# A change to a kernel

A Trainium2 kernel in Tile. Each change is traced through the code before it is run; then its result is given, and at the end why.

## The inputs

From the reference program:

~~~python
D_MODEL = 1024
BATCH = 1
SEQ = 256
DEPTH = 2
CTX_LEN = 256
GRID_W = 64
N_EVEN = (DEPTH + 1) // 2
N_ODD = DEPTH // 2
ALPHA = (2.0 * DEPTH) ** 0.25
BETA = (8.0 * DEPTH) ** -0.25
N_MOD = 9
D_FF = 2816
LN_EPS = 1e-6
D_FOURIER = D_MODEL // 2
FOURIER_GROUPS = 8
D_HYENA = D_MODEL // 2
HY_ORDER = 2
HY_SHORT = 3
HY_EMB = 33
HY_HID = 64
HY_FAST_DECAY = 0.3
HY_SLOW_DECAY = 1.5
HY_TARGET = 1e-2
EV_IN = D_FOURIER + (HY_ORDER + 1) * D_HYENA
CHUNK = 64
GLA_HEADS = 4
GLA_DK = D_MODEL // 16
GLA_DV = D_MODEL // 8
GLA_RANK = 16
GLA_TAU = 16.0
D_GLA = GLA_HEADS * GLA_DV
HG_HEADS = 4
HG_D = 128
D_HG = HG_HEADS * HG_D
OD_SIZES = (GLA_HEADS * GLA_DK, GLA_HEADS * GLA_DK, D_GLA, D_GLA, GLA_RANK, GLA_RANK,
            D_HG, D_HG, D_HG, D_HG, D_HG)
OD_IN = sum(OD_SIZES)
kernel_name = 'hybrid_fourier_hyena_gla_hgrn2_prefix_dit'
_drawn_inputs = setup_inputs
def setup_inputs(seed: int = 0) -> dict:
    key = jax.random.key(seed)
    ks = iter(jax.random.split(key, 28))
    D = D_MODEL
    def nrm(shape, scale):
        return jax.random.normal(next(ks), shape, jnp.float32) * scale
    return {
        'x': nrm((BATCH, SEQ, D), 1.0),
        'c': nrm((BATCH, D), 1.0),
        'ctx': nrm((BATCH, CTX_LEN, D), 1.0),
        'c_ctx': nrm((D,), 1.0),
        'mod_w': nrm((DEPTH, D, N_MOD * D), D ** -0.5),
        'mod_b': nrm((DEPTH, N_MOD * D), 0.02),
        'ffn_w_in': nrm((DEPTH, 2, D, 2 * D_FF), D ** -0.5),
        'ffn_w_out': nrm((DEPTH, 2, D_FF, D), D_FF ** -0.5 * BETA),
        'ln_g': 1.0 + nrm((DEPTH, 3, D), 0.02),
        'ln_b': nrm((DEPTH, 3, D), 0.02),
        'ev_w_in': nrm((N_EVEN, D, EV_IN), D ** -0.5),
        'ev_w_out': nrm((N_EVEN, D_FOURIER + D_HYENA, D), (D_FOURIER + D_HYENA) ** -0.5 * BETA),
        'hy_conv_w': nrm((N_EVEN, HY_SHORT, 3 * D_HYENA), HY_SHORT ** -0.5),
        'hy_conv_b': nrm((N_EVEN, 3 * D_HYENA), 0.02),
        'hy_w1': nrm((N_EVEN, HY_EMB, HY_HID), HY_EMB ** -0.5),
        'hy_b1': nrm((N_EVEN, HY_HID), 0.02),
        'hy_w2': nrm((N_EVEN, HY_HID, HY_HID), HY_HID ** -0.5),
        'hy_b2': nrm((N_EVEN, HY_HID), 0.02),
        'hy_w3': nrm((N_EVEN, HY_HID, 2 * HY_ORDER * D_HYENA), HY_HID ** -0.5),
        'hy_freq': 1.0 + nrm((N_EVEN, HY_HID), 0.02),
        'hy_skip': nrm((N_EVEN, HY_ORDER, D_HYENA), 1.0),
        'od_w_in': nrm((N_ODD, D, OD_IN), D ** -0.5),
        'od_w_out': nrm((N_ODD, D_GLA + D_HG, D), (D_GLA + D_HG) ** -0.5 * BETA),
        'gla_a_up': nrm((N_ODD, 2, GLA_RANK, GLA_HEADS * GLA_DK), GLA_RANK ** -0.5),
        'gla_a_b': nrm((N_ODD, 2, GLA_HEADS * GLA_DK), 0.02),
        'gla_norm_g': 1.0 + nrm((N_ODD, GLA_DV), 0.02),
        'hg_lb': nrm((DEPTH, D_HG), 0.1),
        'hg_norm_g': 1.0 + nrm((N_ODD, HG_D), 0.02),
    }
def setup_inputs(seed=0):
    import zlib
    import numpy as np
    out = dict(_drawn_inputs(seed))
    spreads = {}
    factors = {'ctx': 2.955,
     'hy_conv_b': 6.292,
     'hy_b1': 8.0,
     'hy_b2': 8.0,
     'hy_freq': 8.0,
     'gla_a_b': 8.0,
     'gla_norm_g': 8.0,
     'hg_lb': 5.137,
     'hg_norm_g': 8.0}
    for name, (base, spread) in spreads.items():
        noise = np.random.default_rng([zlib.crc32(name.encode()), seed]).standard_normal(out[name].shape)
        drawn = base * np.exp(spread * noise) if base else spread * noise
        out[name] = jnp.asarray(drawn.astype(out[name].dtype))
    for name, factor in factors.items():
        out[name] = (out[name] * factor).astype(out[name].dtype)
    return out
~~~

## The kernel

This version passes the check below. Parts that the changes do not touch are left out, as marked.

~~~python
from contextlib import ExitStack
import numpy as np
import concourse.bass as bass
import concourse.tile as tile
from concourse import mybir
from concourse._compat import with_exitstack
F32 = mybir.dt.float32
F32R = mybir.dt.float32r
I32 = mybir.dt.int32
AF = mybir.ActivationFunctionType
ALU = mybir.AluOpType
PSUM = bass.MemoryType.PSUM
DRAM = bass.MemoryType.DRAM
P = 128
D = 1024
KD = D // P
L = 256
NT = 4
T = 512
FF = 2816
KF = FF // P
ALPHA = 4.0 ** 0.25
EPS = 1e-6
# ... lines 24 to 30 left out
    ((0, 0), (0, 1)), ((0, 2), (0, 5)), ((0, 3), (0, 4)), ((0, 6), (0, 7)), ((0, 8), (1, 2)),
    ((1, 0), (1, 1)), ((1, 3), (1, 4)), ((1, 5), (1, 8)), ((1, 6), (1, 7)),
]
# ... lines 34 to 69 stand in the diff
def kernel_body(ctx: ExitStack, tc: tile.TileContext, a, out, stop=None):
    nc = tc.nc
# ... lines 72 to 78 stand in the diff
    ctx.enter_context(tc.manual_schedule())
    count = [0]
    def S(shape, dt=F32, name="s"):
        count[0] += 1
        return sp.tile(shape, dt, tag="s", name=f"{name}{count[0]}")
    def H(shape, dt=F32, name="h"):
        count[0] += 1
        return tp.tile(shape, dt, tag="h", name=f"{name}{count[0]}", bufs=5)
    def Q(shape, name="q", dt=F32):
        count[0] += 1
        return tp.tile(shape, dt, tag="q", name=f"{name}{count[0]}", bufs=24)
# ... lines 90 to 97 stand in the diff
            while bg:
                try:
                    next(bg[0])
                    break
                except StopIteration:
                    bg.pop(0)
    def flush():
        while bg:
            step()
    def run(*gens):
        for g in gens:
            for _ in g:
                pass
    def chain(*gens):
        for g in gens:
            yield from g
    def zipped(*gens):
        gens = list(gens)
        while gens:
            for g in list(gens):
                try:
                    next(g)
# ... lines 120 to 127 stand in the diff
    cc = cp.tile([P, 8, 2], F32, name="cc")
    gate_d = dp.tile([6, 2, D], F32, name="gate_d")
    kf_d = dp.tile([2, 2, P, 2, 512], F32, name="kf_d")
    def split(dst_hi, dst_lo, src, lo_eng=None):
        act.copy(dst_hi, src)
        (lo_eng or dve).tensor_tensor(dst_lo, src, dst_hi.bitcast(F32), op=ALU.subtract)
    def rpow(dst, var, eps, scale=1.0):
        n = var.shape[-1]
        t = Q([P, n], name="rp")
        dve.tensor_scalar(t, var, scale, eps, op0=ALU.mult, op1=ALU.add)
        gp.tensor_tensor(dst, t, mhalf.to_broadcast([P, n]), op=ALU.pow)
# ... lines 139 to 147 stand in the diff
        for k in range(KD):
            for i in range(2):
                w = ms.get()
                for h in range(2):
                    j = 2 * i + h
                    pe.matmul(pm[32 * j:32 * j + 32, :], lhsT=cst[:, k, :], rhs=w[:, 512 * h:512 * h + 512],
                              start=(k == 0), stop=(k == KD - 1), tile_position=(0, 32 * j))
                yield
        rr = H([P, 512], name="modr")
        dve.tensor_tensor(rr, pm, bias, op=ALU.add)
        yield
        pt = PS("pt")
        for b in range(4):
            pe.matmul(pt[:, 8 * b:8 * b + 8], lhsT=rr[:, P * b:P * b + P], rhs=sel, start=True, stop=True)
        ptv = pt[:, 0:32].rearrange("p (b j s) -> p b j s", b=4, j=4)
        for i, (l, m) in enumerate(ROUNDS[r]):
            if m in COL_OF:
                add = 1.0 if m in (1, 4, 7) else 0.0
                for s in range(2):
                    dve.tensor_scalar_add(modc[:, l, COL_OF[m], s, :].rearrange("p (j b) -> p j b", j=2),
                                          ptv[:, :, 2 * i:2 * i + 2, s].rearrange("p b j -> p j b"), add)
            else:
                for h in range(2):
                    j = 2 * i + h
                    gp.dma_start(out=gate_d[GATE_ROW[l, m], :, 512 * h:512 * h + 512], in_=rr[32 * j:32 * j + 2, :])
        yield
    X = {}
    hT = {}
    def bcast(src, name):
        t = S([P, D], name=name)
        gp.dma_start(out=t, in_=src.to_broadcast([P, D]))
        return t
    def load_ln(l, n, gate, streams=2):
        g = bcast(a["ln_g"][l, n:n + 1, :], "lng")
        b = bcast(a["ln_b"][l, n:n + 1, :], "lnb")
        gates = [bcast(gate_d[gate, s:s + 1, :], "gate") for s in range(streams)]
        return g, b, gates
    def stats(src):
        st = Q([P, 2, 6], name="st")
        for h in range(2):
            dve.bn_stats(st[:, h, :], src[:, 512 * h:512 * h + 512])
# ... lines 189 to 195 stand in the diff
        yield
        dve.scalar_tensor_tensor(z, X[t], ax, z, op0=ALU.mult, op1=ALU.add)
        yield
        mv = stats(z)
# ... lines 200 to 244 stand in the diff
        pe.matmul(o, lhsT=wl, rhs=xh, start=False, stop=stop)
    def fm_unit(o):
# ... lines 247 to 316 stand in the diff
    def sin_layer(dst, pin, bias, freq):
# ... lines 318 to 386 stand in the diff
                        w = m[:, :, tt, P * ft:P * ft + P]
# ... lines 388 to 401 stand in the diff
        cf, sf = load_split(a["dft_cos"], "cf"), load_split(a["dft_sin"], "sf")
        def conv_group(i0):
            res = []
            for i in range(4):
                if i % 2 == 0:
                    pair = S([P, 2, 2, L], name="cv")
                pu = PS("pu")
                fm_unit(pu)
                step(1)
# ... lines 411 to 413 left out
                act.activation(u, pv, AF.Identity, bias=w[:, 3:4], scale=w[:, 1:2])
# ... lines 415 to 418 left out
        def tok_major(cv, done):
            for t in range(NT):
                pt = PS("pt")
# ... lines 422 to 425 left out
        z, x1, x2 = {}, {}, {}
# ... lines 427 to 429 left out
        def done_x(x):
            def done(t, pt):
                if t % 2 == 0:
                    x[t // 2] = S([P, 2, 512], name="xg")
                act.copy(x[t // 2][:, t % 2], pt)
# ... lines 435 to 490 left out
        gp.dma_start(out=fm_, in_=a["four_f"])
        cl, sl = S([P, 2, L], name="cl"), S([P, 2, L], name="sl")
        gp.dma_start(out=cl, in_=a["four_c"])
        gp.dma_start(out=sl, in_=a["four_s"])
        aT = []
        def a_tile():
            pa = PS("pa")
            fm_unit(pa)
            step(1)
            if len(aT) % 2 == 0:
                aT_.append(S([P, 2, T], name="aT"))
            t = aT_[-1][:, len(aT) % 2]
            act.copy(t, pa)
            aT.append(t)
        aT_ = []
        inverse(0, ys[0], x1, done_z)
        bg.append(tok_major(cv, done_x(x2)))
        a_tile()
        inverse(1, ys[1], x1, done_z)
        a_tile()
        kf = load_k(1)
# ... lines 512 to 519 stand in the diff
            pu = PS("pU")
            for f in range(4):
                pe.matmul(pu[:, P * f:P * f + P], lhsT=aT[f][:, P * t:P * t + P], rhs=fm_, start=True, stop=True)
            if t % 2 == 0:
                up = S([P, 2, 512], name="U")
            u = up[:, t % 2]
            act.copy(u[:, 0:264].rearrange("p (f c) -> p f c", f=4), pu.rearrange("p (f c) -> p f c", f=4)[:, :, 0:66])
# ... lines 527 to 535 stand in the diff
                for tt in range(2):
                    pe.matmul(pp[:, 0:264], lhsT=cl[:, tt, P * lt:P * lt + P], rhs=U[2 * s + tt][:, 0:264],
                              start=tt == 0, stop=tt == 1)
                for tt in range(2):
                    pe.matmul(pq[:, 0:248], lhsT=sl[:, tt, P * lt:P * lt + P], rhs=U[2 * s + tt][:, 264:512],
                              start=tt == 0, stop=tt == 1)
                if lt == 0:
                    yp = S([P, 2, 512], name="yf")
                q = H([P, 8, 31], name="qs")
# ... lines 545 to 548 left out
                dve.tensor_tensor(y[:, :, 2:33], pv[:, :, 2:33], q, op=ALU.subtract)
                dve.tensor_tensor(y[:, :, 33:64], pv[:, :, 2:33], q, op=ALU.add)
                yf[2 * s + lt] = yp[:, lt]
        def to_yt(src, k0):
            for f in range(4):
                pt = PS("pt")
                for t in range(NT):
                    pe.transpose(pt[:, P * t:P * t + P], src[t][:, P * f:P * f + P], ident)
                split(yt[k0 + f][:, 0], yt[k0 + f][:, 1], pt)
                yield
        def done_z2(t, r):
            if t % 2 == 0:
                z2["p"] = S([P, 2, 512], name="z2")
            z2[t] = z2["p"][:, t % 2]
            gp.tensor_copy(z2[t], r)
        fourier(0)
        inverse(0, ys[0], x2, done_z2)
        fourier(1)
# ... lines 567 to 573 stand in the diff
        gp.dma_start(out=b, in_=a["hg_lb"])
        mx = Q([P, 4], name="mx")
        dve.tensor_tensor(mx, b[:, 0], b[:, 1], op=ALU.max)
        e = Q([P, 2, 4], name="le")
        for i in range(2):
            dve.tensor_tensor(e[:, i], b[:, i], mx, op=ALU.subtract)
        act.activation(e, e, AF.Exp)
        sm = Q([P, 4], name="sm")
        dve.tensor_tensor(sm, e[:, 0], e[:, 1], op=ALU.add)
        dve.reciprocal(sm, sm)
        for i in range(2):
            dve.tensor_tensor(e[:, i], e[:, i], sm, op=ALU.mult)
        lb = Q([P, 4], name="lbv")
        dve.tensor_tensor(lb, e[:, 0], e[:, 1], op=ALU.add)
# ... lines 588 to 593 stand in the diff
        for n in range(4):
# ... lines 595 to 601 stand in the diff
        gp.dma_start(out=ab_c, in_=a["gla_a_b"])
        aup = H([32, 2, 256], name="aup")
        gp.dma_start(out=aup, in_=a["gla_up"])
        reset = []
        for d in range(2):
            t = S([P, 2 * T], name="reset")
            gp.dma_start(out=t, in_=a["scan_reset"][d:d + 1, :].to_broadcast([P, 2 * T]))
            reset.append(t)
        masks = H([P, 2, P], I32, name="masks")
        gp.dma_start(out=masks, in_=a["masks"])
# ... lines 612 to 615 left out
        F = [[None] * 3, [None] * 3]
        K = [[None] * 3, [None] * 3]
        G = [[None] * 3, [None] * 3]
        q = [None] * 3
        for d in range(2):
            for i in range(4):
                j = 1 + i // 2
                pf = PS("pf")
# ... lines 624 to 628 left out
                ff, kk = F[d][j][:, i % 2], K[d][j][:, i % 2]
# ... lines 630 to 650 left out
        def fm_lat(scale=None):
            o = PS("ql")
            hi, lo = ws.get()
# ... lines 654 to 669 left out
        ab = H([32, T], name="ab")
# ... lines 671 to 722 left out
        def operands(d, j):
            g, kt, qt = G[d][j], K[d][j], q[j]
            c0, c1 = (0, 1) if d == 0 else (1, 0)
# ... lines 726 to 738 left out
            def last(t, f, c):
# ... lines 740 to 746 left out
            m2 = H([P, 2, 64], name="m2")
# ... lines 748 to 771 left out
            pt, pb = PS("pt"), PS("pb")
# ... lines 773 to 803 left out
        def attend(j, tt):
# ... lines 805 to 809 left out
            for n, f, r, hd in lst:
                for d in range(2):
                    qk, xx = QK[d, j], XX[d, j]
                    for c in (d, 1 - d):
                        kk = (qk if c == d else xx)[r, 1, f, P * tt:P * tt + P]
# ... lines 815 to 843 left out
        def tm_group(tiles):
            y = {t: PS("tm") for t in tiles}
            for kp in range(4):
                wh, wl = ws.get()
# ... lines 848 to 879 left out
        bg.extend([operands(0, 0), operands(1, 0), attend(0, 0), attend(0, 1)])
        y = tm_group((0, 1))
        gn, hn = H([P, P], name="gn"), H([P, P], name="hn")
        gp.dma_start(out=gn, in_=a["gla_norm_g"].to_broadcast([P, P]))
        gp.dma_start(out=hn, in_=a["hg_norm_g"].to_broadcast([P, P]))
# ... lines 885 to 889 left out
        for t in range(2):
            act.copy(gg[:, t], y[t])
# ... lines 892 to 899 stand in the diff
        dve.tensor_tensor(OH, OH, gq, op=ALU.mult)
        def hd4(t):
            return t.rearrange("p (h v) -> p h v", h=4)
        def norm_heads(o, tt, g):
            sq = H([P, 512], name="sq")
            act.activation(sq, o[:, tt], AF.Square)
            ss = Q([P, 4], name="ss")
            dve.tensor_reduce(ss, hd4(sq), axis=mybir.AxisListType.X, op=ALU.add)
            r = Q([P, 4], name="rr")
            rpow(r, ss, EPS, 1.0 / P)
            yield
            for h in range(4):
                c = slice(P * h, P * h + P)
                dve.scalar_tensor_tensor(o[:, tt, c], o[:, tt, c], r[:, h:h + 1], g, op0=ALU.mult, op1=ALU.mult)
            if o is OG:
# ... lines 915 to 923 stand in the diff
                for tt in range(2):
                    pe.transpose(pt[:, P * tt:P * tt + P], o[:, tt, P * f:P * f + P], ident)
                yh, yl = yt[k0 + f][:, 0], yt[k0 + f][:, 1]
                if k0:
                    act.copy(raster(yh), scan_view(pt[:, 0:L]))
# ... lines 929 to 941 stand in the diff
            y = [PS("ya"), PS("yb")]
            for kp in range(4):
                wh, wl = ws.get()
                for t in range(2):
                    for kk in range(2):
                        k = 2 * kp + kk
                        c = slice(512 * kk, 512 * kk + 512)
                        x = hT[k][:, :, P * t:P * t + P]
                        mm3(y[t], x[:, 0], x[:, 1], wh[:, c], wl[:, c], k == 0, k == KD - 1)
                step(1)
            return y
        def transposed(c, t, n, h):
            yield
            pt = PS("pt")
# ... lines 956 to 958 left out
            for f in range(0, n, 2):
                b = hs[2 * c + f // 2]
                src = pt[:, P * f:P * f + 256].rearrange("p (k t) -> p k t", k=2)
                hi, lo = b[:, :, 0, P * t:P * t + P], b[:, :, 1, P * t:P * t + P]
                split(hi, lo, src)
            yield
        def gated(c, pa, pu, n):
            for f in range(0, n, 2):
                hs[2 * c + f // 2] = S([P, 2, 2, L], F32R, name="hl")
            for t in range(2):
                h = H([P, 512], name="ht")
                act.activation(h[:, 0:P * n], pa[t], AF.Silu)
                dve.tensor_tensor(h[:, 0:P * n], h[:, 0:P * n], pu[t], op=ALU.mult)
                bg.append(transposed(c, t, n, h))
# ... lines 973 to 978 left out
        flush()
        def lhs(k, t):
# ... lines 981 to 1002 stand in the diff
            dve.tensor_tensor(o, hT[k][:, 0].bitcast(F32), hT[k][:, 1].bitcast(F32), op=ALU.add)
            sy.dma_start(out=out[k], in_=o)
    def dump_X():
# ... lines 1006 to 1068 stand in the diff
    o = {}
    o["x"] = np.concatenate([i["x"][0], i["ctx"][0]], 0)
    o["c_cols"] = np.stack([i["c"][0], i["c_ctx"]], -1).reshape(8, P, 2).transpose(1, 0, 2)
    o["mod_w"] = i["mod_w"]
    mb = i["mod_b"].reshape(2, 9, 2, 512)
    mod_bias = np.zeros((9, P, 512), f32)
    for r, ms in enumerate(ROUNDS):
        for n, (l, m) in enumerate(ms):
# ... lines 1077 to 1080 left out
    sel = np.zeros((P, 8), f32)
# ... lines 1082 to 1103 left out
    win = np.exp(-t * deltas[None]).astype(f32).reshape(2, P, 512)
    o["hy_win"] = win.transpose(1, 0, 2)
    winb = win[0].copy()
    winb[0] = 0
# ... lines 1108 to 1162 left out
~~~

## The check

Each version is built for the chip and then run in the instruction-level simulator with its race detector on. The run must end, and the outputs must be finite and agree with the reference within bounds. A version can fail by a data race, a semaphore race, a deadlock, NaN or inf, wrong values, a read of memory that it has not written, or a refusal by the build. The simulator fills memory that was never written with NaN and refuses most reads of bytes that still belong to an earlier tile. Tile gives a tile its slot at its first write; tiles of one tag take their slots in the order in which the code first writes them, while other ready work may be reordered; a deadlock over slots is found when the kernel is built.

## Change 1, to the kernel above

~~~diff
--- before.py
+++ after.py
@@ -34,36 +34,45 @@
 GATE_ROW = {(0, 2): 0, (0, 5): 1, (0, 8): 2, (1, 2): 3, (1, 5): 4, (1, 8): 5}
 COL_OF = {0: 0, 1: 1, 3: 2, 4: 3, 6: 4, 7: 5}
 class Stream:
-    def __init__(self, nc, pool, tag, bufs, ahead_load, ahead_split):
-        self.nc, self.pool, self.tag, self.bufs = nc, pool, tag, bufs
+    def __init__(self, nc, pool, tag, bufs, spare, ahead_load, ahead_split):
+        self.nc, self.pool, self.tag, self.bufs, self.spare = nc, pool, tag, bufs, spare
         self.units = []
         self.raw, self.split = {}, {}
         self.n_load = self.n_split = self.pos = 0
         self.ahead_load, self.ahead_split = ahead_load, ahead_split
-    def add(self, src, split=True):
-        self.units.append((src, split))
+    def add(self, src, split=True, spare=False):
+        self.units.append((src, split, spare))
     def load_to(self, i):
         while self.n_load <= min(i, len(self.units) - 1):
-            i_ = self.n_load
-            w = self.pool.tile([P, 1024], F32, tag=self.tag, name=f"{self.tag}{i_}", bufs=self.bufs)
-            self.nc.sync.dma_start(out=w, in_=self.units[i_][0])
-            self.raw[i_] = w
+            j = self.n_load
+            src, split, spare = self.units[j]
+            if self.bufs is None:
+                w = self.spare([P, 1024], F32, self.tag)
+            else:
+                w = self.pool.tile([P, 1024], F32, tag=self.tag, name=f"{self.tag}{j}", bufs=self.bufs)
+            self.nc.sync.dma_start(out=w, in_=src)
+            self.raw[j] = w
             self.n_load += 1
-    def pump(self, i):
-        while self.n_split <= min(i + self.ahead_split, len(self.units) - 1):
+    def split_to(self, i):
+        while self.n_split <= min(i, len(self.units) - 1):
             j = self.n_split
             self.load_to(j + self.ahead_load)
-            if self.units[j][1]:
+            src, split, spare = self.units[j]
+            if split:
                 w = self.raw.pop(j)
-                hi = self.pool.tile([P, 1024], F32R, tag="whi", name=f"whi{j}")
-                lo = self.pool.tile([P, 1024], F32R, tag="wlo", name=f"wlo{j}")
+                if spare:
+                    hi, lo = self.spare([P, 1024], F32R, "hi"), self.spare([P, 1024], F32R, "lo")
+                else:
+                    hi = self.pool.tile([P, 1024], F32R, tag="whi", name=f"whi{j}")
+                    lo = self.pool.tile([P, 1024], F32R, tag="wlo", name=f"wlo{j}")
                 self.nc.scalar.copy(hi, w)
                 self.nc.vector.tensor_tensor(lo, w, hi.bitcast(F32), op=ALU.subtract)
                 self.split[j] = (hi, lo)
             self.n_split += 1
-    def get(self):
+    def get(self, limit=1 << 30):
         i = self.pos
-        self.pump(i)
+        self.split_to(max(i, min(i + self.ahead_split, limit - 1)))
+        self.load_to(self.n_split - 1 + self.ahead_load)
         self.pos += 1
         return self.split.pop(i) if self.units[i][1] else self.raw.pop(i)
 @with_exitstack
@@ -72,7 +81,8 @@
     pe, act, dve, gp, sy = nc.tensor, nc.scalar, nc.vector, nc.gpsimd, nc.sync
     cp = ctx.enter_context(tc.tile_pool(name="cp", bufs=1))
     wp = ctx.enter_context(tc.tile_pool(name="wp", bufs=3))
-    sp = ctx.enter_context(tc.tile_pool(name="sp", bufs=36))
+    sp = ctx.enter_context(tc.tile_pool(name="sp", bufs=31))
+    hp = ctx.enter_context(tc.tile_pool(name="hp", bufs=1))
     tp = ctx.enter_context(tc.tile_pool(name="tp", bufs=4))
     ps = ctx.enter_context(tc.tile_pool(name="ps", bufs=8, space=PSUM))
     dp = ctx.enter_context(tc.tile_pool(name="dp", bufs=1, space=DRAM))
@@ -90,8 +100,8 @@
     def PS(name="ps"):
         count[0] += 1
         return ps.tile([P, 512], F32, tag="ps", name=f"{name}{count[0]}")
-    ws = Stream(nc, wp, "raw", 3, 2, 2)
-    ms = Stream(nc, wp, "mraw", 3, 2, 0)
+    ws = Stream(nc, wp, "raw", 3, S, 2, 2)
+    ms = Stream(nc, wp, "mraw", None, S, 2, 0)
     bg = []
     def step(n=1):
         for _ in range(n):
@@ -120,8 +130,24 @@
                 except StopIteration:
                     gens.remove(g)
             yield
+    def paced(g, n):
+        while True:
+            for _ in range(n):
+                try:
+                    next(g)
+                except StopIteration:
+                    return
+            yield
+    def finish(last, r):
+        gens = [chain(*bg), *last]
+        bg.clear()
+        if r is not None:
+            ms.load_to(len(ms.units) - 1)
+            gens.append(paced(mod_round(r, True), 2))
+        run(zipped(*gens))
     ident = cp.tile([P, P], F32, name="ident")
     sel = cp.tile([P, 8], F32, name="sel")
+    ones = cp.tile([P, P], F32, name="ones")
     mhalf = cp.tile([P, 1], F32, name="mhalf")
     modc = cp.tile([P, 2, 6, 2, 8], F32, name="modc")
     cst = cp.tile([P, 8, 32], F32, name="cst")
@@ -139,9 +165,13 @@
     def queue_mod(r):
         for k in range(KD):
             for l, m in ROUNDS[r]:
-                ms.add(a["mod_w"][l, P * k:P * k + P, D * m:D * m + D], split=False)
-    def mod_round(r):
+                ms.add(a["mod_w"][l, P * k:P * k + P, D * m:D * m + D], False)
+    def mod_prefetch(r, n):
         queue_mod(r)
+        ms.load_to(ms.pos + n - 1)
+    def mod_round(r, queued=False):
+        if not queued:
+            queue_mod(r)
         bias = H([P, 512], name="modb")
         gp.dma_start(out=bias, in_=a["mod_bias"][r])
         pm = PS("pm")
@@ -189,7 +219,7 @@
         mv = Q([P, 2], name="mv")
         dve.bn_aggr(mv, st)
         return mv
-    def post_ln(t, y, gate, g, b, ax, eps):
+    def post_ln(t, y, gate, g, b, ax, eps, pool=False):
         z = S([P, D], name="z")
         for h in range(2):
             dve.tensor_tensor(z[:, 512 * h:512 * h + 512], y[h], gate[:, 512 * h:512 * h + 512], op=ALU.mult)
@@ -200,45 +230,67 @@
         rstd = Q([P, 1], name="rstd")
         rpow(rstd, mv[:, 1:2], eps)
         yield
-        dve.scalar_tensor_tensor(z, z, mv[:, 0:1], g, op0=ALU.subtract, op1=ALU.mult)
-        yield
         x1 = S([P, D], name="x")
-        dve.scalar_tensor_tensor(x1, z, rstd, b, op0=ALU.mult, op1=ALU.add)
+        if pool:
+            nb = Q([P, 1], name="nb")
+            dve.scalar_tensor_tensor(nb, mv[:, 0:1], -1.0, rstd, op0=ALU.mult, op1=ALU.mult)
+            act.activation(z, z, AF.Identity, bias=nb, scale=rstd)
+            yield
+            gp.tensor_tensor(z, z, g, op=ALU.mult)
+            yield
+            gp.tensor_tensor(x1, z, b, op=ALU.add)
+        else:
+            dve.scalar_tensor_tensor(z, z, mv[:, 0:1], g, op0=ALU.subtract, op1=ALU.mult)
+            yield
+            dve.scalar_tensor_tensor(x1, z, rstd, b, op0=ALU.mult, op1=ALU.add)
         X[t] = x1
         yield
     def norm(t, store):
         mv = stats(X[t])
+        yield
         rstd = Q([P, 1], name="rstd")
         rpow(rstd, mv[:, 1:2], EPS)
         yield
         nb = Q([P, 1], name="nb")
         dve.scalar_tensor_tensor(nb, mv[:, 0:1], -1.0, rstd, op0=ALU.mult, op1=ALU.mult)
         xn = S([P, D], name="xn")
-        act.activation(xn, X[t], AF.Identity, bias=nb, scale=rstd)
+        for h in range(2):
+            c = slice(512 * h, 512 * h + 512)
+            act.activation(xn[:, c], X[t][:, c], AF.Identity, bias=nb, scale=rstd)
         store[t] = xn
         yield
     def new_hT():
+        t = hp.tile([P, KD, 2, T], F32R, tag="hT", name=f"hT{count[0]}")
         for k in range(KD):
-            hT[k] = S([P, 2, T], F32R, name="hT")
-    def to_hT(s, store, l, m, perm=None):
-        for kp in range(4):
-            pt = PS("ptr")
-            for kk in range(2):
-                for t in range(2):
-                    k = 2 * kp + kk
-                    pe.transpose(pt[:, 256 * kk + P * t:256 * kk + P * t + P], store[2 * s + t][:, P * k:P * k + P], ident)
-            hm = H([P, 2, L], name="hm")
-            for kk in range(2):
-                k = 2 * kp + kk
-                dve.tensor_scalar(hm[:, kk, :], pt[:, 256 * kk:256 * kk + 256],
-                                  modc[:, l, COL_OF[m + 1], s, k:k + 1], modc[:, l, COL_OF[m], s, k:k + 1],
-                                  op0=ALU.mult, op1=ALU.add)
-                split(hT[k][:, 0, L * s:L * s + L], hT[k][:, 1, L * s:L * s + L], hm[:, kk, :])
-                if perm is not None:
-                    hv = hm[:, kk, :].rearrange("p (r w) -> p w r", r=4)
-                    split(perm[k][:, 0, :].rearrange("p (w r) -> p w r", r=4),
-                          perm[k][:, 1, :].rearrange("p (w r) -> p w r", r=4), hv, gp)
-            yield
+            hT[k] = t[:, k]
+        hT["all"] = t
+    def to_hT(t, g, xn, l, m):
+        s = t // 2
+        pt = PS("ptr")
+        for i in range(4):
+            pe.transpose(pt[:, P * i:P * i + P], xn[:, P * (4 * g + i):P * (4 * g + i) + P], ident)
+        yield
+        hm = H([P, 4, P], name="hm")
+        for i in range(4):
+            k = 4 * g + i
+            sc, sh = modc[:, l, COL_OF[m + 1], s, k:k + 1], modc[:, l, COL_OF[m], s, k:k + 1]
+            if (t + g) % 2:
+                dve.tensor_scalar(hm[:, i], pt[:, P * i:P * i + P], sc, sh, op0=ALU.mult, op1=ALU.add)
+            else:
+                act.activation(hm[:, i], pt[:, P * i:P * i + P], AF.Identity, bias=sh, scale=sc)
+        yield
+        dst = hT["all"][:, 4 * g:4 * g + 4, :, P * t:P * t + P]
+        split(dst[:, :, 0], dst[:, :, 1], hm, gp if (t + g) % 2 else dve)
+        yield
+    def close(t, y, gate, g, b, ax, eps, nxt, pool=False):
+        yield from post_ln(t, y, gate, g, b, ax, eps, pool)
+        if nxt is None:
+            return
+        xn = {}
+        yield from norm(t, xn)
+        if "all" not in hT:
+            new_hT()
+        yield from zipped(to_hT(t, 0, xn[t], *nxt), to_hT(t, 1, xn[t], *nxt))
     def mm3(o, wh, wl, xh, xl, start, stop):
         pe.matmul(o, lhsT=wh, rhs=xh, start=start, stop=False)
         pe.matmul(o, lhsT=wh, rhs=xl, start=False, stop=False)
@@ -247,70 +299,92 @@
         hi, lo = ws.get()
         for k in range(KD):
             mm3(o, hi[:, P * k:P * k + P], lo[:, P * k:P * k + P], hT[k][:, 0, :], hT[k][:, 1, :], k == 0, k == KD - 1)
-    def tok_out(lhs, nk, tiles, fill=None):
+    def tok_mm(y, w, lhs, k, t, nk):
+        hh, hl = lhs(k, t)
+        for h in range(2):
+            c = slice(512 * h, 512 * h + 512)
+            mm3(y[h], hh, hl, w[0][:, c], w[1][:, c], k == 0, k == nk - 1)
+    def tok_out(lhs, nk, tiles, fill=None, tail=0, done=None):
         y = {t: (PS("y"), PS("y")) for t in tiles}
-        for k in range(nk):
-            wh, wl = ws.get()
+        for k in range(nk - tail):
+            w = ws.get()
             for t in tiles:
-                hh, hl = lhs(k, t)
-                for h in range(2):
-                    c = slice(512 * h, 512 * h + 512)
-                    mm3(y[t][h], hh, hl, wh[:, c], wl[:, c], k == 0, k == nk - 1)
+                tok_mm(y[t], w, lhs, k, t, nk)
             if fill:
                 fill(k)
+        held = {}
+        last = ws.pos + tail
+        limit = 1 << 30 if all(u[2] for u in ws.units[ws.pos:last]) else last
+        for t in tiles:
+            for k in range(nk - tail, nk):
+                if k not in held:
+                    held[k] = ws.get(limit)
+                tok_mm(y[t], held[k], lhs, k, t, nk)
+                if fill:
+                    fill(k)
+            if done:
+                done(t, y[t])
         return y
+    TAIL = 6
     def queue_ffn(l, i):
         for f in range(KF):
             for au in range(2):
                 ws.add(a["ffn_in"][l, i, f, au])
-        for _ in range(2):
+        for s in range(2):
             for k in range(KF):
-                ws.add(a["ffn_out"][l, i, P * k:P * k + P, :])
+                ws.add(a["ffn_out"][l, i, P * k:P * k + P, :], True, s == 1 and k >= KF - TAIL)
     def ffn(l, i):
-        hs = []
+        hs = [{}, {}]
         for f in range(KF):
+            if f % 2 == 0:
+                for s in range(2):
+                    hs[s][f // 2] = S([P, 2, 2, L], F32R, name="hh")
             pa, pu = PS("pa"), PS("pu")
             fm_unit(pa)
-            step(1)
+            step(2)
             fm_unit(pu)
-            step(1)
+            step(2)
             sa = H([P, T], name="sa")
             act.activation(sa, pa, AF.Silu)
             dve.tensor_tensor(sa, sa, pu, op=ALU.mult)
-            h = S([P, 2, T], F32R, name="hh")
-            split(h[:, 0], h[:, 1], sa, gp)
-            hs.append(h)
+            for s in range(2):
+                h = hs[s][f // 2][:, f % 2]
+                split(h[:, 0], h[:, 1], sa[:, L * s:L * s + L], gp)
         flush()
         return hs
-    def ffn_close(l, i, hs, l2, m2, perm=None):
-        g, b, gates = load_ln(l, 2 * i, GATE_ROW[l, 8 if i else 2])
-        store = {}
+    def ffn_close(l, i, hs, nxt, r=None):
+        ln = [None]
         def lhs(k, t):
-            return hs[k][:, 0, P * t:P * t + P], hs[k][:, 1, P * t:P * t + P]
-        def close(s, y):
-            for t in (2 * s, 2 * s + 1):
-                yield from post_ln(t, y[t], gates[s], g, b, 2 * ALPHA, 4 * EPS)
-                yield from norm(t, store)
-            yield
-            yield
-            if s == 0:
-                new_hT()
-            yield from to_hT(s, store, l2, m2, perm if s == 0 else None)
-        y = tok_out(lhs, KF, (0, 1))
-        bg.append(close(0, y))
-        step(1)
+            h = hs[t // 2][k // 2][:, k % 2]
+            c = slice(P * (t % 2), P * (t % 2) + P)
+            return h[:, 0, c], h[:, 1, c]
         def fill(k):
-            if k < KF - 1:
-                step(1)
-            if k == 8:
-                pass
-        y = tok_out(lhs, KF, (2, 3), lambda k: step(1))
+            if k == KF - 4:
+                ln[0] = load_ln(l, 2 * i, GATE_ROW[l, 8 if i else 2])
+        def closing(t, y):
+            g, b, gates = ln[0]
+            return close(t, y, gates[t // 2], g, b, 2 * ALPHA, 4 * EPS, nxt)
+        y = tok_out(lhs, KF, (0, 1), fill)
+        hT.clear()
+        bg.append(zipped(closing(0, y[0]), closing(1, y[1])))
+        def fill(k):
+            step(1)
+            if r is not None and 4 <= k < 9:
+                if k == 4:
+                    queue_mod(r)
+                ms.load_to(ms.pos + k - 4)
+        last = []
+        def done(t, y):
+            if t == 2:
+                bg.append(closing(t, y))
+            else:
+                last.append(closing(t, y))
+        tok_out(lhs, KF, (2, 3), fill, TAIL, done)
         hs.clear()
-        bg.append(close(1, y))
-        flush()
+        finish(last, r)
     def load_split(src, name):
         r = H([P, 2, 256], name="dftraw")
-        gp.dma_start(out=r, in_=src)
+        act.dma_start(out=r, in_=src)
         t = S([P, 2, 2, 256], F32R, name=name)
         split(t[:, 0], t[:, 1], r)
         return t
@@ -318,69 +392,81 @@
         v = H([64, L], name="sv")
         dve.tensor_scalar(v, pin, bias, freq, op0=ALU.add, op1=ALU.mult)
         n = H([64, L], name="sn")
+        yield
         dve.tensor_scalar(n, v, 1.0 / TWO_PI, MAGIC, op0=ALU.mult, op1=ALU.add)
         dve.tensor_scalar_add(n, n, -MAGIC)
+        yield
         for c in (PI2_HI, PI2_MID, PI2_LO):
             dve.scalar_tensor_tensor(v, n, -c, v, op0=ALU.mult, op1=ALU.add)
         dve.tensor_scalar(v, v, PI_F, -PI_F, op0=ALU.min, op1=ALU.max)
         act.activation(dst, v, AF.Sin)
+        yield
     def filters():
-        zt = H([33, L], name="zt")
-        gp.dma_start(out=zt, in_=a["hy_z"])
-        w12 = H([64, 2, 64], name="w12")
-        gp.dma_start(out=w12[0:33, 0, :], in_=a["hy_w1"])
-        gp.dma_start(out=w12[:, 1, :], in_=a["hy_w2"])
+        f = hp.tile([P, 8, 1024], F32, tag="hT", name="filt")
+        def W(tag, name):
+            count[0] += 1
+            return wp.tile([P, 2, 512], F32, tag=tag, name=f"{name}{count[0]}")
+        w3 = [f[0:64, o, :].rearrange("p (d c) -> p d c", d=2) for o in range(2)]
+        win, skip = (f[:, n, :].rearrange("p (i c) -> p i c", i=2) for n in (2, 3))
+        winb, na = f[:, 4, 0:512], (f[:, 4, 512:1024], f[:, 7, 0:512])
+        dft = f[:, 5, :].rearrange("p (m a c) -> p m a c", m=2, a=2)
+        zt, w1, w2 = f[0:33, 6, 0:L], f[0:33, 6, 256:320], f[0:64, 6, 320:384]
+        hd = f[0:64, 6, 512:1024].rearrange("p (i t) -> p i t", i=2)
         hc = Q([64, 3], name="hc")
-        gp.dma_start(out=hc, in_=a["hy_cols"])
-        w3 = [S([64, 2, 512], name="w3") for _ in range(2)]
+        for dst, src in ((zt, "hy_z"), (w1, "hy_w1"), (hc, "hy_cols"), (w2, "hy_w2")):
+            act.dma_start(out=dst, in_=a[src])
+        act.dma_start(out=w3[0], in_=a["hy_w3"][:, :, 0, :])
+        act.dma_start(out=win, in_=a["hy_win"])
+        act.dma_start(out=winb, in_=a["hy_winb"])
+        act.dma_start(out=dft[:, 0], in_=a["dft_cos"])
+        act.dma_start(out=dft[:, 1], in_=a["dft_sin"])
+        yield
+        act.dma_start(out=w3[1], in_=a["hy_w3"][:, :, 1, :])
         for o in range(2):
-            gp.dma_start(out=w3[o], in_=a["hy_w3"][:, :, o, :])
-        win = S([P, 2, 512], name="win")
-        gp.dma_start(out=win, in_=a["hy_win"])
-        winb = H([P, 512], name="winb")
-        gp.dma_start(out=winb, in_=a["hy_winb"])
-        ones = H([P, P], name="ones")
-        dve.memset(ones, 1.0)
-        cf = load_split(a["dft_cos"], "cf")
-        sf = load_split(a["dft_sin"], "sf")
-        hd = H([64, 2, L], name="hd")
-        p1 = PS("p1")
-        pe.matmul(p1[0:64, 0:L], lhsT=w12[0:33, 0, :], rhs=zt, start=True, stop=True)
-        sin_layer(hd[:, 0], p1[0:64, 0:L], hc[:, 0:1], hc[:, 2:3])
-        p2 = PS("p2")
-        pe.matmul(p2[0:64, 0:L], lhsT=w12[:, 1, :], rhs=hd[:, 0], start=True, stop=True)
-        sin_layer(hd[:, 1], p2[0:64, 0:L], hc[:, 1:2], hc[:, 2:3])
-        for o in range(2):
-            skip = H([P, 512], name="skip")
-            gp.dma_start(out=skip, in_=a["hy_skip"][o:o + 1, :].to_broadcast([P, 512]))
-            na = S([P, 512], name="na")
-            sd = []
+            act.dma_start(out=skip[:, o], in_=a["hy_skip"][o:o + 1, :].to_broadcast([P, 512]))
+        yield
+        for i, w, x in ((0, w1, zt), (1, w2, hd[:, 0])):
+            p1 = PS("p1")
+            pe.matmul(p1[0:64, 0:L], lhsT=w, rhs=x, start=True, stop=True)
+            yield from sin_layer(hd[:, i], p1[0:64, 0:L], hc[:, i:i + 1], hc[:, 2:3])
+        cf, sf = S([P, 2, 2, 256], F32R, name="cf"), S([P, 2, 2, 256], F32R, name="sf")
+        def spectrum(o):
+            fbs, sd = [], []
             for tt in range(2):
-                fb = S([P, 2, 512], name="fb")
+                fb = W("raw", "fb")
+                fbs.append(fb)
                 for dr in range(2):
                     pf = PS("pf")
                     pe.matmul(pf, lhsT=hd[:, 1, P * tt:P * tt + P], rhs=w3[o][:, dr, :], start=True, stop=True)
                     dve.tensor_tensor(fb[:, dr], pf, winb if (dr == 1 and tt == 0) else win[:, tt], op=ALU.mult)
-                ab = S([P, 2, 512], name="ab")
-                dve.scalar_tensor_tensor(ab, fb, -1.0, fb, op0=ALU.mult, op1=ALU.max)
-                if tt == 0:
-                    gp.tensor_tensor(na, ab[:, 0], ab[:, 1], op=ALU.add)
-                else:
-                    for dr in range(2):
-                        gp.tensor_tensor(na, na, ab[:, dr], op=ALU.add)
-                s2 = S([P, 2, 512], name="s2")
-                gp.tensor_tensor(s2[:, 0], fb[:, 0], fb[:, 1], op=ALU.add)
+                    yield
+            for tt in range(2):
+                fb = fbs[tt]
+                s2 = W("wlo", "s2")
+                dve.tensor_tensor(s2[:, 0], fb[:, 0], fb[:, 1], op=ALU.add)
                 gp.tensor_tensor(s2[:, 1], fb[:, 0], fb[:, 1], op=ALU.subtract)
+                ab = W("whi", "ab")
+                act.activation(ab, fb, AF.Abs)
+                yield
                 hl = S([P, 2, 512], F32R, name="fhi"), S([P, 2, 512], F32R, name="flo")
-                split(hl[0], hl[1], s2)
                 sd.append(hl)
+                for c in range(2):
+                    split(hl[0][:, c], hl[1][:, c], s2[:, c])
+                    if c == 0:
+                        if tt == 0:
+                            gp.tensor_tensor(na[o], ab[:, 0], ab[:, 1], op=ALU.add)
+                        else:
+                            for dr in range(2):
+                                gp.tensor_tensor(na[o], na[o], ab[:, dr], op=ALU.add)
+                    yield
             pn = PS("pn")
-            pe.matmul(pn, lhsT=ones, rhs=na, start=True, stop=True)
-            rs = S([P, 512], name="rs")
+            pe.matmul(pn, lhsT=ones, rhs=na[o], start=True, stop=True)
+            rs = H([P, 512], name="rs")
             dve.tensor_scalar_add(rs, pn, 1e-6)
             dve.reciprocal(rs, rs)
+            yield
             for c, m in ((0, cf), (1, sf)):
-                kk = S([P, 2, 512], name="kk")
+                kk = W("raw", "kk")
                 for ft in range(2):
                     pk = PS("pk")
                     for tt in range(2):
@@ -388,14 +474,25 @@
                         mm3(pk, w[:, 0], w[:, 1], sd[tt][0][:, c], sd[tt][1][:, c], tt == 0, tt == 1)
                     dve.tensor_tensor(kk[:, ft], pk, rs, op=ALU.mult)
                     if c == 0:
-                        dve.tensor_tensor(kk[:, ft], kk[:, ft], skip, op=ALU.add)
-                gp.dma_start(out=kf_d[o, c], in_=kk)
+                        gp.tensor_tensor(kk[:, ft], kk[:, ft], skip[:, o], op=ALU.add)
+                    yield
+                sy.dma_start(out=kf_d[o, c], in_=kk)
+        def consts():
+            for i, m in enumerate((cf, sf)):
+                split(m[:, 0], m[:, 1], dft[:, i], gp)
+                yield
+        s0, s1 = spectrum(0), spectrum(1)
+        yield from zipped(s0_head(s0, 4), consts())
+        yield from zipped(s0, s1)
+    def s0_head(g, n):
+        for _ in range(n):
+            next(g)
             yield
     def queue_even():
         for f in (4, 5, 6, 7, 8, 9, 10, 11, 12, 13, 14, 15, 0, 1, 2, 3):
             ws.add(a["ev_in"][f])
         for k in range(KD):
-            ws.add(a["ev_out"][P * k:P * k + P, :])
+            ws.add(a["ev_out"][P * k:P * k + P, :], True, k < 5)
     def even_mixer():
         cw = S([P, 12, 4], name="cw")
         gp.dma_start(out=cw, in_=a["hy_conv"])
@@ -512,8 +609,7 @@
         a_tile()
         a_tile()
         flush()
-        for k in range(KD):
-            hT.pop(k)
+        hT.clear()
         ys = [forward(0, kf)]
         U = []
         for t in range(NT):
@@ -527,9 +623,9 @@
             act.copy(u[:, 264:512].rearrange("p (f c) -> p f c", f=4), pu.rearrange("p (f c) -> p f c", f=4)[:, :, 66:128])
             U.append(u)
         ys.append(forward(1, kf))
-        yt, yf, z2 = {}, {}, {}
-        for k in range(KD):
-            yt[k] = S([P, 2, T], F32R, name="yT")
+        yf, z2 = {}, {}
+        new_hT()
+        yt = hT
         def fourier(s):
             for lt in range(2):
                 pp, pq = PS("pp"), PS("pq")
@@ -567,7 +663,6 @@
         inverse(1, ys[1], x2, done_z2)
         run(to_yt(yf, 0))
         run(to_yt(z2, 4))
-        return yt
     lbc = cp.tile([P, 4, 2], F32, name="lbc")
     def lower_bound():
         b = Q([P, 2, 4], name="lb")
@@ -588,6 +683,7 @@
         dve.tensor_tensor(lb, lb, e[:, 0], op=ALU.subtract)
         dve.tensor_scalar(lbc[:, :, 1], lb, -0.5, 0.5, op0=ALU.mult, op1=ALU.add)
         dve.tensor_tensor(lbc[:, :, 0], lb, lbc[:, :, 1], op=ALU.add)
+        yield
     def queue_odd():
         for f in range(17):
             ws.add(a["od_fm"][f])
@@ -595,7 +691,7 @@
             for kp in range(4):
                 ws.add(a["od_tm"][n, kp])
         for k in range(KD):
-            ws.add(a["od_out"][P * k:P * k + P, :])
+            ws.add(a["od_out"][P * k:P * k + P, :], True, k < 5)
     NS = 5
     def odd_mixer():
         ab_c = Q([P, 2, 2], name="abc")
@@ -892,8 +988,7 @@
         gq = S([P, 2, 512], name="gp")
         permute(gq, gg)
         flush()
-        for k in range(KD):
-            hT.pop(k)
+        hT.clear()
         act.activation(rg, rg, AF.Silu)
         act.activation(gq, gq, AF.Tanh, scale=0.5)
         dve.tensor_scalar(gq, gq, 0.5, 0.5, op0=ALU.mult, op1=ALU.add)
@@ -915,9 +1010,8 @@
                 dve.tensor_tensor(o[:, tt], o[:, tt], rg[:, tt], op=ALU.mult)
             yield
         run(zipped(*[norm_heads(o, tt, g) for o, g in ((OG, gn), (OH, hn)) for tt in range(2)]))
-        yt = {}
-        for k in range(KD):
-            yt[k] = S([P, 2, L], F32R, name="yT")
+        new_hT()
+        yt = {k: hT[k][:, :, 0:L] for k in range(KD)}
         for k0, o in ((0, OG), (4, OH)):
             for f in range(4):
                 pt = PS("pt")
@@ -929,13 +1023,12 @@
                     dve.tensor_tensor(raster(yl), scan_view(pt[:, 0:L]), raster(yh).bitcast(F32), op=ALU.subtract)
                 else:
                     split(yh, yl, pt[:, 0:L])
-        return yt
     def queue_ffn_lat(l, i):
         for c in range(11):
             for kp in range(4):
                 ws.add(a["ffn_tm"][c, kp])
         for k in range(KF):
-            ws.add(a["ffn_out"][l, i, P * k:P * k + P, :])
+            ws.add(a["ffn_out"][l, i, P * k:P * k + P, :], True, k >= KF - TAIL)
     def ffn_lat(l, i):
         hs = {}
         def chunk():
@@ -981,22 +1074,26 @@
             b = hs[k // 2][:, k % 2]
             return b[:, 0, P * t:P * t + P], b[:, 1, P * t:P * t + P]
         g, b, gates = load_ln(l, 2 * i, GATE_ROW[l, 8], 1)
-        y = tok_out(lhs, KF, (0, 1))
-        for t in range(2):
-            run(post_ln(t, y[t], gates[0], g, b, 2 * ALPHA, 4 * EPS))
-    def mixer_close(l, yt, tiles_of, l2, m2):
-        g, b, gates = load_ln(l, 1, GATE_ROW[l, 5], len(tiles_of))
-        store = {}
+        def final(t, y):
+            yield from close(t, y, gates[0], g, b, 2 * ALPHA, 4 * EPS, None)
+            sy.dma_start(out=out[0, P * t:P * t + P, :], in_=X[t])
+        tok_out(lhs, KF, (0, 1), lambda k: step(2), TAIL, lambda t, y: bg.append(final(t, y)))
+        flush()
+    def mixer_close(l, tiles, nxt, r=None):
+        g, b, gates = load_ln(l, 1, GATE_ROW[l, 5], tiles[-1] // 2 + 1)
+        if r is not None:
+            mod_prefetch(r, 5)
         def lhs(k, t):
-            return yt[k][:, 0, P * t:P * t + P], yt[k][:, 1, P * t:P * t + P]
-        y = tok_out(lhs, KD, [t for ts in tiles_of for t in ts])
-        yt.clear()
-        for s, ts in enumerate(tiles_of):
-            for t in ts:
-                run(post_ln(t, y[t], gates[s], g, b, ALPHA, EPS), norm(t, store))
-        new_hT()
-        for s in range(len(tiles_of)):
-            run(to_hT(s, store, l2, m2))
+            return hT[k][:, 0, P * t:P * t + P], hT[k][:, 1, P * t:P * t + P]
+        last = []
+        def done(t, y):
+            c = close(t, y, gates[t // 2], g, b, ALPHA, EPS, nxt)
+            if t == tiles[-1]:
+                last.append(c)
+            else:
+                bg.append(c)
+        tok_out(lhs, KD, tiles, lambda k: step(2), KD, done)
+        finish(last, r)
     def dump_hT():
         for k in range(KD):
             o = H([P, T], name="o")
@@ -1006,63 +1103,81 @@
         for t in range(NT):
             sy.dma_start(out=out[t], in_=X[t])
     sy.dma_start(out=cc, in_=a["c_cols"])
+    act.dma_start(out=ident, in_=a["ident"])
     for t in range(NT):
         X[t] = S([P, D], name="x")
         sy.dma_start(out=X[t], in_=a["x"][P * t:P * t + P, :])
-    gp.dma_start(out=ident, in_=a["ident"])
-    gp.dma_start(out=sel, in_=a["sel"])
     gp.memset(cst, 0.0)
     dve.memset(mhalf, -0.5)
+    dve.memset(ones, 1.0)
     act.activation(cst[:, :, 0:2], cc, AF.Silu)
-    lower_bound()
     queue_ffn(0, 0)
     queue_even()
     queue_ffn(0, 1)
     queue_ffn(1, 0)
     queue_odd()
     queue_ffn_lat(1, 1)
+    fl = filters()
+    next(fl)
+    act.dma_start(out=sel, in_=a["sel"])
+    queue_mod(0)
+    ms.load_to(2)
+    next(fl)
+    ms.load_to(10)
     store = {}
-    run(zipped(*[norm(t, store) for t in range(NT)]))
-    run(filters())
-    run(mod_round(0))
+    for t in range(NT):
+        for _ in range(3):
+            next(fl, None)
+        mv = norm(t, store)
+        next(mv)
+        store[t] = mv
+    nm = list(store.values())
+    mr = mod_round(0, True)
+    for n in range(16):
+        next(mr)
+        ms.load_to(n + 11)
+        for _ in range(2):
+            next(fl, None)
+        if 3 <= n < 7:
+            run(nm[n - 3])
+    run(fl)
+    ws.load_to(2)
+    run(mr)
+    ws.split_to(2)
     new_hT()
-    run(to_hT(0, store, 0, 0), to_hT(1, store, 0, 0))
+    for g in range(2):
+        run(zipped(*[to_hT(t, g, store[t], 0, 0) for t in range(NT)]))
     store.clear()
     if stop == "hT":
         return dump_hT()
-    bg += [mod_round(1), mod_round(2)]
+    bg += [lower_bound(), mod_round(1), mod_round(2)]
     hs = ffn(0, 0)
-    ffn_close(0, 0, hs, 0, 3)
+    ffn_close(0, 0, hs, (0, 3), 3)
     if stop == "ffn0":
         return dump_X()
-    bg += [mod_round(3)]
-    yt = even_mixer()
+    even_mixer()
     if stop == "even":
-        hT.update(yt)
         return dump_hT()
-    mixer_close(0, yt, ((0, 1), (2, 3)), 0, 6)
+    mixer_close(0, (0, 1, 2, 3), (0, 6), 4)
     if stop == "evx":
         return dump_X()
-    bg += [mod_round(4), mod_round(5)]
+    bg += [mod_round(5)]
     hs = ffn(0, 1)
-    ffn_close(0, 1, hs, 1, 0)
+    ffn_close(0, 1, hs, (1, 0), 6)
     if stop == "l0":
         return dump_X()
-    bg += [mod_round(6), mod_round(7)]
+    bg += [mod_round(7)]
     hs = ffn(1, 0)
-    ffn_close(1, 0, hs, 1, 3)
+    ffn_close(1, 0, hs, (1, 3), 8)
     if stop == "ffn1":
         return dump_X()
-    bg += [mod_round(8)]
-    yt = odd_mixer()
-    mixer_close(1, yt, ((0, 1),), 1, 6)
+    odd_mixer()
+    mixer_close(1, (0, 1), (1, 6))
     if stop == "odx":
         for t in range(2):
             sy.dma_start(out=out[t], in_=X[t])
         return
     ffn_lat(1, 1)
-    for t in range(2):
-        sy.dma_start(out=out[0, P * t:P * t + P, :], in_=X[t])
 def lay_out(inputs):
     f32 = np.float32
     i = {k: np.asarray(v) for k, v in inputs.items()}
~~~

### Trace

1. Hunks in order.
   - `Stream`: a `spare` allocator; split units may take S slots; `get` gains `limit`.
   - Pools: `sp` 36→31, new `hp` (bufs=1). `mraw` goes: `ms` loads into S.
   - New `paced`, `finish`, `ones`. `mod_round` may be queued earlier.
   - `post_ln`/`norm`: extra yields and a `pool` branch.
   - `hT`: one `hp` tile [128,8,2,512]. `to_hT` now runs per token tile and half.
   - `close`, `tok_mm`, `tok_out` with `tail`/`done`; `ffn` stores `hs[s][f//2]`.
   - `filters`: generator over one `hp` tile plus `raw`/`whi`/`wlo` tiles.
   - Mixers write `yt` into hT. `ffn_lat`, `mixer_close` and the driver are reordered.

2. Space, in bytes per partition.
   - `wp` 3 tags × 3 × 4096 = 36864; `sp` 31 × 4096 = 126976; `hp` 8·2·512·4 = 32768; H 5 × 2048 = 10240; Q about 24 × 64 = 1536.
   - `cp`: ident 512, ones 512, modc 768, cst 1024, the small ones about 160, so about 2976.
   - The sum is 211360. The Trainium skill gives about 208 KiB usable (212992). Visible growth is 512: +32768 +512 −20480 −12288. It fits, by a small margin.

3. Stream slots. Does `raw` (3) overflow?
   - Splitting j first calls `load_to(j+2)`, so j, j+1, j+2 are live; j is then popped. After the loop, `load_to(n_split-1+2)` leaves two live.
   - `whi`/`wlo`: get(i) has split i..i+2, three pairs, with i−1 already consumed.
   - `ev_out` marks k<5 spare and k=5,6,7 not. All eight are held, so three pairs use the ring. `limit = last`, because not all are spare, stops a fourth split. Closed.

4. The start-up and its S slots.
   - X takes 4. `ms.load_to(2)` then `load_to(10)` hold 11. At trip n, n+1 units are used and min(n+12,16) loaded, so 11 live at n=0, still 11 at n=4, 0 after n=15.
   - Add cf and sf (2), xn (4), and hl, 4 per spectrum (8): at most 29 of 31.
   - `raw` in `filters`: the head writes fb0 and fb1. In the zip, s1 writes fb2 while fb0 is read by `s2` and `ab`; fb3 comes after those reads, so fb1, fb2, fb3 fill three slots. s0 reaches `kk` after fb1 and fb2 have had their last reads: fb3 plus kk. No cycle.

5. Who writes the filter views before they are read?
   - Row 6 holds zt 0:256, w1 256:320, w2 320:384, hd 512:1024, all disjoint. Row 4 holds winb and `na[0]`, row 7 `na[1]`, row 5 dft. Each input has an act DMA traced before its read; `hd[:, 0]` is written by the first `sin_layer` before the second matmul.
   - `na[o]` is set by tt=0 before the tt=1 accumulation. `ones` is memset in the driver before the filters run. cf and sf come from `consts()`, zipped with the head and exhausted before the zip of s0 and s1 reaches `m[:, :, tt, ...]`.
   - `new_hT()` takes the single `hp` slot only after `run(fl)`. Closed.

6. Engine legality. GpSimd cannot touch PSUM, as the Trainium skill's PSUM page states.
   - The new gp operations read `fb`, `ab`, `kk`, `skip`, `dft`, `hm`: all SBUF. PSUM tiles `pf`, `pk`, `ptr` are read by dve or act only. `act.activation(hm[:, i], pt..., bias=sh, scale=sc)` takes [P,1] scalars. The act and sync DMAs neither cast nor accumulate.

7. Modulation order. Every round must be traced before its use.
   - Rounds 1 and 2 run in `ffn(0,0)`: 88 steps against about 37 yields, then `flush()`. They supply gate (0,2) and (0,3)/(0,4).
   - Round 3 in `finish` supplies (0,6); round 4 in the mixer's `finish` supplies (0,8) and (1,2); round 5 is flushed in `ffn(0,1)` for (1,0); round 6 precedes (1,3); 7 precedes (1,5) and (1,8); 8 precedes (1,6). Each comes before its reader.

8. hT in place. `mixer_close` never clears `hT`, and `close` tests `"all" not in hT`. Does the next hT overwrite yt under later matmuls?
   - With `tail=KD`, tile t finishes all eight k before `done(t, ...)`. `to_hT(t)` writes columns `P*t:P*t+P` alone; later tiles read other columns. The WAR on column t follows trace order, which Tile tracks.
   - In the odd case `new_hT` leaves columns 256:512 unwritten, but tiles (0,1) and `ffn_lat` read t<2 only.
   - In `ffn_close`, `hT.clear()` follows the last `fm_unit`, so the bufs=1 slot is free for the new tile. Closed.

9. `ffn_close`, S slots by hand.
   - After `ffn`: hs 22 + X 4 = 26. At k=18 of the first pass nine hs[0] tiles are gone: 13 + 4 + 4 LN = 21.
   - Second pass, k=8: hs 7, X 4, LN 4, ms 5, z/xn at most 6: about 26.
   - Tail: hi/lo 12, hs 3, X 4, LN 4, ms 5 = 28, plus one z while tile 2 closes: 29, with the old X freed before `x1`, and held pairs freeing as t=3 proceeds.
   - `finish`: X 4, LN 4, ms 16, two closings about 4: 28. Under 31.

10. PSUM and H there.
   - The y of tiles 0,1 take 4 banks and y of 2,3 another 4. The first `step` frees the old four, and zipped `ptr` takes up to four: exactly eight. In `finish`: y3, ptr and pm are below eight.
   - H: four `hm` at most while no mod round runs; in `finish` closing 2 is six steps ahead, so its `hm` and closing 3's do not meet. Five suffice.

11. Mixers. After the last `fm`/`tm` get two spare units are split, adding 4 S tiles.
   - Formerly 36 less 8 hT or yt left 28; now 31 less 4 leaves 27 in that stretch. The even mixer's visible tiles after the last unit (X, cf, sf, cl, sl, aT, x1, x2, U, yf, z2, ys, k) look below that, but `forward`, `inverse` and the odd operands are left out, so a one-slot shortfall cannot be ruled out.
   - `mixer_close` itself: X 4, LN 4, ms 5, spare 10, plus a closing's three: 26.

12. Weighing. No printed line gives a certain fault. The riskiest access is `to_hT` writing into the tile that still serves as yt; the per-tile order in `tok_out` with `done` after the last k closes it. What remains is a build-time deadlock over S in the mixers' unprinted stretch. The forecast is a pass.

Verdict before the run: it passes the check (chance of passing: 75 in 100).

### Result

The version passed the check.

## Why change 1 passed

A near version deadlocked:

~~~text
DeadlockException: Deadlock detected!
Tile whi112_4656 (needed by I-4658, InstTensorCopy from kernel.py::68) is waiting for a slot of tag 'whi' of pool 'wp' (bufs=3); all of that tag's slots are held by whi109_4620, whi110_4632, whi111_4644.
Tile raw115_4666 (needed by I-4667, InstDMACopy from kernel.py::53) is waiting for a slot of tag 'raw' of pool 'wp' (bufs=3); all of that tag's slots are held by raw112_4630, raw113_4642, raw114_4654.
If the tiles on a line above must be live at the same time, raise bufs= for their tag or give some of them another tag.
  line 1258, in kernel: build(nc, arrays, (1, L, D))
  line 1251, in build: with tile.TileContext(nc) as tc:
~~~

From that version to this one (the hunks that bear on the fault; 11 others are left out):

~~~diff
--- before.py
+++ after.py
@@ -70,8 +70,8 @@
                 self.split[j] = (hi, lo)
             self.n_split += 1
-    def get(self):
+    def get(self, limit=1 << 30):
         i = self.pos
-        self.split_to(i + self.ahead_split)
-        self.load_to(i + self.ahead_split + self.ahead_load)
+        self.split_to(max(i, min(i + self.ahead_split, limit - 1)))
+        self.load_to(self.n_split - 1 + self.ahead_load)
         self.pos += 1
         return self.split.pop(i) if self.units[i][1] else self.raw.pop(i)
@@ -314,8 +314,10 @@
                 fill(k)
         held = {}
+        last = ws.pos + tail
+        limit = 1 << 30 if all(u[2] for u in ws.units[ws.pos:last]) else last
         for t in tiles:
             for k in range(nk - tail, nk):
                 if k not in held:
-                    held[k] = ws.get()
+                    held[k] = ws.get(limit)
                 tok_mm(y[t], held[k], lhs, k, t, nk)
                 if fill:
~~~

The place that could most easily have broken is the `whi`/`wlo` ring (3 slots each) in `mixer_close(0, ...)`. The queue holds 88 units for `queue_ffn(0, 0)`, then 16 `ev_in` units (88 to 103) and 8 `ev_out` units (104 to 111). `True, k < 5` sends 104 to 108 to S slots, so 109, 110 and 111 fill the ring. With `tail` = `KD`, `held` keeps all eight until tile 3 has used them.

The near version's `get` ran `self.split_to(i + self.ahead_split)`. At unit 110, during tile 0, that split unit 112, the first unit of `queue_ffn(0, 1)`. The message says so: `whi112` waits while `whi109`, `whi110` and `whi111` hold the tag; `raw115` is stuck behind it, since `raw112` awaits that split.

The rest of the cycle is likely this: the split stands on ScalarE and VectorE ahead of tile 0's closing. The closing's `ptr` transposes read the `xn` that this closing writes and are traced ahead of tile 3's matmuls on TensorE, so tile 3 never releases `whi109` to `whi111`.

Here `limit` is `last` = 112, because not every tail unit is spare, so `min(i + self.ahead_split, limit - 1)` stops at 111. The odd mixer has the same 5 and 3 pattern. In `ffn_close` and `ffn_lat` all six tail units are spare, so look-ahead is harmless. The rule, that a tag's slots are held by live tiles, is in the message.

On a chip. No chip run of this version is shown, and a pass in the simulator leaves that open.

The trace in hindsight. Step 3 decided it: three non-spare pairs fill the ring and `limit = last` "stops a fourth split". It does not say why a fourth split would close a cycle. Step 12 instead ranks the `to_hT` write into yt as riskiest; the near run points to the ring.

Recounted: 29 S slots at start-up, 88 steps against 37 yields, 21 then 28 S slots in `ffn_close`, 26 in `mixer_close`, 512 bytes of visible growth.

Step 2 rests on estimates for Q and the small `cp` tiles, step 11 on left-out mixer lines. The result settles both for this build: the space fits, and 27 slots suffice in the mixers.

To carry over. When a change holds several streamed weights across all output tiles, count the held tiles per ring tag and check that look-ahead cannot ask for one more before the last reader.
